# A change to a kernel

A Trainium2 kernel in Tile. Each change is traced through the code before it is run; then its result is given, and at the end why.

## The inputs

From the reference program:

~~~python
D_MODEL = 1024
BATCH = 1
SEQ = 256
DEPTH = 2
MLA_HEADS = 8
MLA_NOPE = 64
MLA_ROPE = 32
MLA_QK = MLA_NOPE + MLA_ROPE
MLA_V = 64
Q_LORA = 384
KV_LORA = 256
ROPE_THETA = 10000.0
Q_BLOCK = 128
MLA_WIDTH = MLA_HEADS * MLA_V
HG_HEADS = 4
HG_DK = 128
HG_DV = 128
HG_CHUNK = 32
HG_KW = HG_HEADS * HG_DK
HG_WIDTH = HG_HEADS * HG_DV
D_FF = -(-8 * D_MODEL // (3 * 256)) * 256
NORM_EPS = 1e-6
IN_SPLITS = (Q_LORA, KV_LORA, MLA_ROPE, HG_KW, HG_KW, HG_WIDTH, HG_WIDTH, D_MODEL, D_MODEL)
D_IN = sum(IN_SPLITS)
HEAD_DIM = 64
N_ATTN_HEADS = 8
N_KV_HEADS = 2
GQA_GROUP = N_ATTN_HEADS // N_KV_HEADS
ATTN_WIDTH = N_ATTN_HEADS * HEAD_DIM
KV_WIDTH = N_KV_HEADS * HEAD_DIM
ROPE_DIM = HEAD_DIM // 4
ROPE_THETA_2 = 500000.0
DILATED_PATTERNS = ((128, 1), (512, 4), (2048, 16))
ATTN_BLOCK = 128
SSM_HEAD_DIM = 64
SSM_HEADS = 16
SSM_INNER = SSM_HEADS * SSM_HEAD_DIM
SSM_GROUPS = 2
D_STATE = 128
CONV_WIDTH = 4
CHUNK = 128
CONV_CH = SSM_INNER + 2 * SSM_GROUPS * D_STATE
def setup_inputs(seed=0):
    out = dict(first_inputs(seed))
    for name, value in second_inputs(seed + 1).items():
        if name != "x":
            out[name + "_2"] = value
    return out
def setup_inputs(seed=0):
    import zlib
    import numpy as np
    out = dict(_drawn_inputs(seed))
    spreads = {}
    factors = {'mla_norm_cq': 8.0,
     'mla_norm_ckv': 8.0,
     'mla_q_norm': 8.0,
     'mla_k_norm': 8.0,
     'hg_out_norm': 3.833,
     'conv_b_2': 5.426,
     'ssm_norm_2': 14.013,
     'norm_ffn_2': 3.865,
     'final_norm_2': 8.146}
    for name, (base, spread) in spreads.items():
        noise = np.random.default_rng([zlib.crc32(name.encode()), seed]).standard_normal(out[name].shape)
        drawn = base * np.exp(spread * noise) if base else spread * noise
        out[name] = __import__('jax').numpy.asarray(drawn.astype(out[name].dtype))
    for name, factor in factors.items():
        out[name] = (out[name] * factor).astype(out[name].dtype)
    return out
~~~

## The kernel

This version passes the check below. Parts that the changes do not touch are left out, as marked.

~~~python
import math
from contextlib import ExitStack
import numpy as np
import concourse.bass as bass
import concourse.tile as tile
from concourse import mybir
from concourse._compat import with_exitstack
F32 = mybir.dt.float32
F32R = mybir.dt.float32r
I32 = mybir.dt.int32
U8 = mybir.dt.uint8
AF = mybir.ActivationFunctionType
ALU = mybir.AluOpType
AX = mybir.AxisListType
D = 1024
T = 256
P = 128
NC = D // P
DFF = 2816
NF = DFF // P
L = 2
NH = 8
EPS1 = 1e-6
EPS2 = 1e-5
RSQRT_SEED = 1597463007.0
NEG = -2.0 ** 99
QPERM = [0, 4, 1, 5, 2, 6, 3, 7]
LEVELS = (1, 2, 4, 8, 16)
def _cdiv(a, b):
    return -(-a // b)
def _unit(w, k0, kn, cols):
    blk = w[k0 * P:(k0 + kn) * P][:, cols]
    return np.ascontiguousarray(blk.reshape(kn, P, -1).transpose(1, 0, 2)).reshape(-1)
# ... lines 34 to 79 left out
def _plan_ffn(suffix, last):
# ... lines 81 to 84 left out
    if not last:
        for m in range(8):
            for k0 in (0, 11):
                u.append(("w_down" + suffix, k0, 11, r(128 * m, 128 * m + 128)))
    else:
        for h in range(2):
            for k0 in range(0, NF, 4):
                u.append(("w_down" + suffix, k0, min(4, NF - k0), r(512 * h, 512 * h + 512)))
    return u
def _plans():
    out = []
    for l in range(L):
        out.append((f"wa{l}", l, _plan_a()))
        out.append((f"fa{l}", l, _plan_ffn("", False)))
    for l in range(L):
        out.append((f"wb{l}", l, _plan_b()))
        out.append((f"fb{l}", l, _plan_ffn("_2", l == L - 1)))
    return out
def _usize(u):
    nm, k0, kn, cols = u
    return kn * len(cols) * (2 if isinstance(nm, tuple) else 1)
def _fm_cols():
    c, at = {}, 0
    def add(name, n):
        nonlocal at
        c[name] = (at, n)
        at += n
# ... lines 112 to 125 left out
    c, at = {}, 0
    def add(name, n):
        nonlocal at
        c[name] = (at, n)
        at += n
# ... lines 131 to 139 left out
def _const_cols():
    c, at = {}, 0
    def add(name, n):
        nonlocal at
        c[name] = (at, n)
        at += n
    add("ident", 128)
    add("triu", 128)
    add("ropec", 64)
    add("ropes", 64)
    add("invf", 8)
    return c, at
# ... lines 152 to 154 left out
    def put(name, v):
        o, w = cols[name]
        a[:, o:o + w] = np.asarray(v).reshape(P, w)
# ... lines 158 to 167 left out
    add = np.where(cnt > 0, np.log(np.maximum(cnt, 1).astype(np.float64)), NEG)
# ... lines 169 to 204 left out
    def put(name, v):
        o, w = cols[name]
        a[:, o:o + w] = v
    def fm(v):
        return v.reshape(-1, P).T
# ... lines 210 to 224 left out
    def swap(v):
        return np.concatenate([v[80:96], v[64:80]])
# ... lines 227 to 240 left out
def hybrid_stack_kernel(ctx: ExitStack, tc: tile.TileContext, A: dict, out: bass.AP,
                        stages=("a0", "a1", "b0", "b1"), final=True):
    nc = tc.nc
    V, S, G, PE = nc.vector, nc.scalar, nc.gpsimd, nc.tensor
    cp = ctx.enter_context(tc.tile_pool(name="cp", bufs=1))
    wp = ctx.enter_context(tc.tile_pool(name="wp", bufs=3))
    sp = ctx.enter_context(tc.tile_pool(name="sp", bufs=2))
    tp = ctx.enter_context(tc.tile_pool(name="tp", bufs=4))
    pm = ctx.enter_context(tc.tile_pool(name="pm", bufs=4, space=bass.MemoryType.PSUM))
    pq = ctx.enter_context(tc.tile_pool(name="pq", bufs=4, space=bass.MemoryType.PSUM))
    dp = ctx.enter_context(tc.tile_pool(name="dp", bufs=1, space=bass.MemoryType.DRAM))
    uid = [0]
    def nm(s):
        uid[0] += 1
        return f"{s}_{uid[0]}"
    def sb(tag, shape, dt=F32):
        return sp.tile(shape, dt, tag=tag, name=nm(tag), bufs=SLOTS[tag])
    def tiny(n, name="t"):
        return tp.tile([P, n], F32, tag=f"t{n}", name=nm(name), bufs=5 if n == 32 else 4 if n == 16 else 6)
    def psm():
        return pm.tile([P, 512], F32, tag="mm", name=nm("mm"))
    def psq(tag):
        return pq.tile([P, 512], F32, tag=tag, name=nm(tag), bufs=PSB[tag])
    WFB, WSB = 3, 6
    SLOTS = {"q": 4, "h": 4, "t": 4, "Z": 2, "Dm": 1, "sg": 1, "r": 8, "pr": 2, "PT": 2, "m": 2, "OF": 1, "hv": 2}
    PSB = {"at": 2, "rc": 2}
# ... lines 267 to 269 left out
    x = cp.tile([P, NC, T], F32, tag="x", name="x")
    pfm = cp.tile([P, nfm], F32, tag="pfm", name="pfm")
    prow = cp.tile([P, nrw], F32, tag="prow", name="prow")
    cst = cp.tile([P, ncs], F32, tag="cst", name="cst")
    hgm = cp.tile([P, len(LEVELS) + 1, P], U8, tag="hgm", name="hgm")
    pos_i = cp.tile([P, 2], I32, tag="pos", name="pos_i")
    ones = cp.tile([P, P], F32, tag="ones", name="ones")
# ... lines 277 to 284 left out
    G.tensor_copy(out=hgm, in_=hgi)
    nc.scalar.dma_start(out=pos_i, in_=A["pos"])
    V.memset(ones, 1.0)
    def fm(name, c=None):
        o, n = fmc[name]
        return pfm[:, o:o + n] if c is None else pfm[:, o + c:o + c + 1]
    def rw(name):
        o, n = rwc[name]
        return prow[:, o:o + n]
    def cs(name):
        o, n = csc[name]
        return cst[:, o:o + n]
    ident = cs("ident")
    triu = cs("triu")
    idr = cp.tile([P, P], F32R, tag="idr", name="idr")
    mskR = cp.tile([P, 896], F32R, tag="mskR", name="mskR")
    dilL = cp.tile([P, 384], F32R, tag="dilL", name="dilL")
    mst = sb("h", [P, 896])
    nc.scalar.dma_start(out=mst, in_=A["msk"])
    G.tensor_copy(out=idr, in_=ident)
    G.tensor_copy(out=mskR, in_=mst)
    G.tensor_tensor(out=dilL, in0=mst[:, 512:896], in1=mskR[:, 512:896].bitcast(F32), op=ALU.subtract)
    causR, caus1R, negR = mskR[:, 0:P], mskR[:, P:3 * P], mskR[:, 3 * P:4 * P]
    dil0R, dil1R = [mskR[:, 512:640], dilL[:, 0:P]], [mskR[:, 640:896], dilL[:, P:3 * P]]
    class Stream:
        def __init__(self, name, plan):
            self.ap, self.plan, self.i, self.off = A[name], plan, 0, 0
        def next(self):
            u = self.plan[self.i]
            n = _usize(u)
            kn = u[2]
            src = self.ap[self.off:self.off + P * n].rearrange("(p f) -> p f", p=P)
            per = n // kn
            res = []
            k = 0
            while k < kn:
                m = min(kn - k, 1024 // per)
                if kn - k - m == 1 and m > 1:
                    m = _cdiv(kn - k, 2)
                wf = wp.tile([P, 1024], F32, tag="wf", name=nm("wf"), bufs=WFB)
                wh = wp.tile([P, 1024], F32R, tag="wh", name=nm("wh"), bufs=WSB)
                wl = wp.tile([P, 1024], F32R, tag="wl", name=nm("wl"), bufs=WSB)
                c = m * per
                f = wf[:, :c]
                nc.sync.dma_start(out=f, in_=src[:, k * per:k * per + c])
                S.activation(wh[:, :c], f, AF.Copy)
                V.tensor_tensor(out=wl[:, :c], in0=f, in1=wh[:, :c].bitcast(F32), op=ALU.subtract)
                res.append((wh[:, :c].rearrange("p (k c) -> p k c", k=m),
                            wl[:, :c].rearrange("p (k c) -> p k c", k=m), m))
                k += m
            self.i += 1
            self.off += P * n
            return res
    streams = {n: Stream(n, p) for n, l, p in _plans()}
    def mm3(ps, sh, sl, mh, ml, start, stop):
        PE.matmul(ps, lhsT=sh, rhs=mh, start=start, stop=False)
        PE.matmul(ps, lhsT=sh, rhs=ml, start=False, stop=False)
        PE.matmul(ps, lhsT=sl, rhs=mh, start=False, stop=stop)
    def lin_fm(ps, units, c0, xh, xl):
        tot = sum(u[2] for u in units)
        k = 0
        for wh, wl, kn in units:
            for j in range(kn):
                mm3(ps, wh[:, j, c0:c0 + P], wl[:, j, c0:c0 + P], xh[k], xl[k], k == 0, k == tot - 1)
                k += 1
    def lin_tm(tiles, units, xh, xl, n, k0=0, first=True, last=True):
        tot = sum(u[2] for u in units)
        k = 0
        for wh, wl, kn in units:
            for j in range(kn):
                for t in range(2):
                    mm3(tiles[t], xh[k0 + k][:, t * P:t * P + P], xl[k0 + k][:, t * P:t * P + P],
                        wh[:, j, :n], wl[:, j, :n], first and k == 0, last and k == tot - 1)
                k += 1
    def rsqrt(src, n, scale, eps):
        v = tiny(n, "rv")
        y = tiny(n, "ry")
        a = tiny(n, "ra")
        V.tensor_scalar(out=v, in0=src, scalar1=scale, scalar2=eps, op0=ALU.mult, op1=ALU.add)
        V.tensor_scalar(out=y.bitcast(I32), in0=v.bitcast(I32), scalar1=-0.5, scalar2=RSQRT_SEED,
                        op0=ALU.mult, op1=ALU.add)
        for _ in range(3):
            V.tensor_tensor(out=a, in0=y, in1=y, op=ALU.mult)
            V.scalar_tensor_tensor(out=a, in0=a, scalar=-0.5, in1=v, op0=ALU.mult, op1=ALU.mult)
            V.scalar_tensor_tensor(out=y, in0=a, scalar=1.5, in1=y, op0=ALU.add, op1=ALU.mult)
        return y
    def split(dsth, dstl, src, scale=1.0):
        S.activation(dsth, src, AF.Copy if isinstance(scale, float) else AF.Identity, scale=scale)
        V.scalar_tensor_tensor(out=dstl, in0=src, scalar=scale, in1=dsth.bitcast(F32), op0=ALU.mult, op1=ALU.subtract)
    def norm_prep(gname, eps):
        xh = cp.tile([P, NC, T], F32R, tag="xh", name=nm("xh"))
        xl = cp.tile([P, NC, T], F32R, tag="xl", name=nm("xl"))
        for c in range(NC):
            split(xh[:, c], xl[:, c], x[:, c], fm(gname, c))
        ss = [psq("rc"), psq("rc")]
        for c in range(0, NC, 2):
            sq = sb("m", [P, 2, T])
# ... lines 382 to 390 left out
        dg = tp.tile([P, T], F32, tag="dg", name=nm("dg"), bufs=1)
        for t in range(2):
            V.tensor_scalar(out=dg[:, t * P:t * P + P], in0=ident, scalar1=r[:, t:t + 1], scalar2=None, op0=ALU.mult)
        pb = psq("rc")
        PE.matmul(pb[:, 0:T], lhsT=ones, rhs=dg, start=True, stop=True)
        rb = tp.tile([P, T], F32, tag="rb", name=nm("rb"), bufs=1)
        S.activation(rb, pb[:, 0:T], AF.Copy)
        return [xh[:, c] for c in range(NC)], [xl[:, c] for c in range(NC)], r, rb
    def rb2(rb):
        return rb.rearrange("p (o t) -> p o t", o=1).to_broadcast([P, 2, T])
    def transpose_split(src_of, nch, scale_of, ptags):
        hs, ls = [], []
        for c in range(0, nch, 2):
            ps = psq(ptags[c // 2 % len(ptags)]).rearrange("p (c t) -> p c t", c=2)
            m = min(2, nch - c)
            for j in range(m):
                for t in range(2):
                    PE.transpose(ps[:, j, t * P:t * P + P], src_of(c + j, t), ident)
            h = sb("r", [P, 2, T], F32R)
            l = sb("r", [P, 2, T], F32R)
            sc = [scale_of(c + j) for j in range(m)]
            if m == 2 and sc[0] is sc[1]:
                split(h, l, ps, sc[0])
            else:
                for j in range(m):
                    split(h[:, j], l[:, j], ps[:, j], sc[j])
            for j in range(m):
                hs.append(h[:, j])
                ls.append(l[:, j])
        return hs, ls
    def out_residual(st, hs, ls):
        for p in range(4):
            ps = psm().rearrange("p (m t) -> p m t", m=2)
            u = st.next()
            for m in range(2):
                lin_fm(ps[:, m], u, m * P, hs, ls)
            V.tensor_tensor(out=x[:, 2 * p:2 * p + 2], in0=x[:, 2 * p:2 * p + 2], in1=ps, op=ALU.add)
    def attention(units, qk, vs, maskR, out, kvh):
        for t, hs in units:
            n = t + 1
            nh = len(hs)
            ps = psq("at").rearrange("p (h k) -> p h k", h=nh)
            for i, m in enumerate(maskR[t]):
                PE.matmul(ps, lhsT=idr, rhs=m.rearrange("p (o k) -> p o k", o=1).to_broadcast([P, nh, n * P]),
                          start=i == 0, stop=False, skip_group_check=True)
            for h in range(nh):
                q, k = qk(hs[h], t)
                PE.matmul(ps[:, h], lhsT=q, rhs=k[:, 0:n * P], start=False, stop=True, skip_group_check=True)
            mx = tiny(nh, "mx")
            V.tensor_reduce(out=mx, in_=ps, axis=AX.X, op=ALU.max, negate=True)
            pr = sb("pr", [P, nh, n * P])
            for h in range(nh):
                S.activation(pr[:, h], ps[:, h], AF.Exp, bias=mx[:, h:h + 1])
            pt = psq("at").rearrange("p (h k) -> p h k", k=P)
            for i in range(4):
                PE.transpose(pt[:, i], pr.rearrange("p h (a k) -> p (h a) k", k=P)[:, i], ident)
            PT = sb("PT", [P, 4, P])
            S.activation(PT, pt, AF.Copy)
            po = psq("at")[:, 0:nh * 65].rearrange("p (h d) -> p h d", h=nh)
            for h in range(nh):
                for a in range(n):
                    PE.matmul(po[:, h], lhsT=PT[:, h * n + a], rhs=vs[a][:, kvh(hs[h])], start=a == 0, stop=a == n - 1)
            rs = tiny(nh, "rs")
            V.reciprocal(out=rs.rearrange("p (h o) -> p h o", o=1), in_=po[:, :, 64:65])
            step = hs[1] - hs[0]
            V.tensor_tensor(out=out[t][:, hs[0]:hs[-1] + 1:step], in0=po[:, :, 0:64],
                            in1=rs.rearrange("p (h o) -> p h o", o=1).to_broadcast([P, nh, 64]), op=ALU.mult)
    def hidden_slots():
        for tag in ("h", "t", "q"):
            for _ in range(4):
                s = sb(tag, [P, 2, 2, T], F32R)
                for j in range(2):
                    yield s[:, j]
    def ffn(st, gname, eps, last):
        xh, xl, r, rb = norm_prep(gname, eps)
        hh, hl = [], []
        slots = hidden_slots()
        for j in range(NF):
            u = st.next()
            ps = psm().rearrange("p (m t) -> p m t", m=2)
            for m in range(2):
# ... lines 472 to 477 left out
            if j % 2 == 0:
                h2, l2 = next(slots), next(slots)
            split(h2[:, j % 2], l2[:, j % 2], hid)
            hh.append(h2[:, j % 2])
            hl.append(l2[:, j % 2])
        if not last:
            for p in range(4):
                ps = psm().rearrange("p (m t) -> p m t", m=2)
                for m in range(2):
                    us = st.next() + st.next()
                    lin_fm(ps[:, m], us, 0, hh, hl)
                V.tensor_tensor(out=x[:, 2 * p:2 * p + 2], in0=x[:, 2 * p:2 * p + 2], in1=ps, op=ALU.add)
            return None
        pss = []
        for h in range(2):
# ... lines 493 to 495 left out
            for i in range(n):
                u = st.next()
                lin_tm(ps, u, hh, hl, 512, k0=k0, first=i == 0, last=i == n - 1)
                k0 += sum(v[2] for v in u)
# ... lines 500 to 506 left out
    def lower_bound():
        lbt = tp.tile([P, 9, 4], F32, tag="lbt", name="lbt", bufs=1)
        a0, a1 = fm("lb0"), fm("lb1")
        V.tensor_tensor(out=lbt[:, 0], in0=a0, in1=a1, op=ALU.max)
        V.tensor_tensor(out=lbt[:, 1], in0=a0, in1=lbt[:, 0], op=ALU.subtract)
        V.tensor_tensor(out=lbt[:, 2], in0=a1, in1=lbt[:, 0], op=ALU.subtract)
        S.activation(lbt[:, 1:3], lbt[:, 1:3], AF.Exp)
        V.tensor_tensor(out=lbt[:, 3], in0=lbt[:, 1], in1=lbt[:, 2], op=ALU.add)
        V.reciprocal(out=lbt[:, 3], in_=lbt[:, 3])
        V.tensor_tensor(out=lbt[:, 1], in0=lbt[:, 1], in1=lbt[:, 3], op=ALU.mult)
        V.tensor_tensor(out=lbt[:, 2], in0=lbt[:, 2], in1=lbt[:, 3], op=ALU.mult)
        V.tensor_tensor(out=lbt[:, 4], in0=lbt[:, 1], in1=lbt[:, 2], op=ALU.add)
        V.tensor_tensor(out=lbt[:, 4], in0=lbt[:, 4], in1=lbt[:, 1], op=ALU.subtract)
        V.tensor_scalar(out=lbt[:, 4], in0=lbt[:, 4], scalar1=0.0, scalar2=None, op0=ALU.max)
        V.tensor_scalar(out=lbt[:, 5], in0=lbt[:, 4], scalar1=-1.0, scalar2=1.0, op0=ALU.mult, op1=ALU.add)
        V.tensor_scalar(out=lbt[:, 6], in0=lbt[:, 5], scalar1=0.5, scalar2=None, op0=ALU.mult)
        V.tensor_tensor(out=lbt[:, 7], in0=lbt[:, 6], in1=lbt[:, 4], op=ALU.add)
        return lbt
    def layer_a(l):
# ... lines 526 to 529 left out
        gqk = tp.tile([P, 64], F32, tag="gqk", name=nm("gqk"), bufs=1)
        G.tensor_tensor(out=gqk, in0=rw(f"qn{l}")[:, :64], in1=rw(f"kn{l}")[:, :64], op=ALU.mult)
        tabs = []
        for g, gs in ((f"qn{l}", f"qsw{l}"), (f"kn{l}", f"ksw{l}")):
            ta = tp.tile([P, 2, 32], F32, tag="ta", name=nm("ta"), bufs=2)
            tb = tp.tile([P, 2, 32], F32, tag="tb", name=nm("tb"), bufs=2)
# ... lines 536 to 540 left out
        V.tensor_scalar(out=rhalf, in0=r, scalar1=0.5, scalar2=None, op0=ALU.mult)
        pcq = [psm(), psm()]
        lin_tm([p[:, :384] for p in pcq], st.next() + st.next(), xh, xl, 384)
        pkv = [psm(), psm()]
        lin_tm([p[:, :288] for p in pkv], st.next() + st.next(), xh, xl, 288)
        ssl = tiny(4, "ssl")
        kpe = tp.tile([P, 2, 32], F32, tag="kpe", name=nm("kpe"), bufs=1)
# ... lines 548 to 554 left out
        V.tensor_scalar(out=ssl[:, 0:2], in0=ssl[:, 0:2], scalar1=256.0 / 384.0, scalar2=None, op0=ALU.mult)
        rl = rsqrt(ssl, 4, 1.0 / 256, EPS1)
        for t in range(2):
# ... lines 558 to 560 left out
            V.tensor_scalar(out=c[:, 384:], in0=pkv[t][:, :256], scalar1=r[:, t:t + 1], scalar2=rl[:, 2 + t:3 + t],
                            op0=ALU.mult, op1=ALU.mult)
        ch, cl = transpose_split(lambda c, t: cn[t][:, c * P:c * P + P], 5,
                                 lambda c: fm(f"ncq{l}", c) if c < 3 else fm(f"nckv{l}", c - 3), ("at",))
        def pair_fm(dst):
            for p in range(2):
                ps = psm().rearrange("p (m t) -> p m t", m=2)
                u = st.next()
                for m in range(2):
                    lin_fm(ps[:, m], u, m * P, xh, xl)
                V.tensor_tensor(out=dst[:, 2 * p:2 * p + 2], in0=ps, in1=rb2(rb), op=ALU.mult)
        hf = sb("q", [P, 4, T])
        pair_fm(hf)
        PP = sb("h", [P, 4, T])
        SP = sb("h", [P, 4, T])
        kk = sb("h", [P, 4, T])
        S.activation(PP, hf, AF.Tanh, scale=0.5)
        S.activation(kk, hf, AF.Sigmoid, scale=-1.0)
        if l == 0:
            V.tensor_scalar(out=PP, in0=PP, scalar1=0.5, scalar2=0.5, op0=ALU.mult, op1=ALU.add)
        else:
            for c in range(4):
                V.tensor_scalar(out=PP[:, c], in0=PP[:, c], scalar1=lbt[:, 6, c:c + 1], scalar2=lbt[:, 7, c:c + 1],
# ... lines 584 to 587 left out
        av = [tp.tile([P, 8, 65], F32, tag="av", name=nm("av"), bufs=2) for _ in range(2)]
        ssh = tiny(32, "ssh")
        for t in range(2):
            G.memset(av[t][:, :, 64:65], 1.0)
        for hlf in range(2):
            ps = [psm(), psm()]
            lin_tm([p[:, :384] for p in ps], st.next(), ch, cl, 384)
            for t in range(2):
                S.activation(qs[t][:, 4 * hlf:4 * hlf + 4], ps[t][:, :384].rearrange("p (h d) -> p h d", h=4), AF.Copy)
        ps = [psm(), psm()]
        lin_tm(ps, st.next(), ch, cl, 512, k0=3)
        for t in range(2):
            S.activation(ks[t][:, :, 0:64], ps[t].rearrange("p (h d) -> p h d", h=8), AF.Copy)
        ps = [psm(), psm()]
        lin_tm(ps, st.next(), ch, cl, 512, k0=3)
        for t in range(2):
            S.activation(av[t][:, :, 0:64], ps[t].rearrange("p (h d) -> p h d", h=8), AF.Copy)
        ssp = tiny(2, "ssp")
        for t in range(2):
# ... lines 607 to 613 left out
            jk = tp.tile([P, 32], F32, tag="jk32", name=nm("jk"), bufs=2)
# ... lines 615 to 618 left out
            rt = tp.tile([P, 8, 32], F32, tag="rt", name=nm("rt"), bufs=1)
            G.tensor_tensor(out=rt[:, :, 0:16], in0=qs[t][:, :, 80:96],
                            in1=tb[:, t:t + 1, 0:16].to_broadcast([P, 8, 16]), op=ALU.mult)
            G.tensor_tensor(out=rt[:, :, 16:32], in0=qs[t][:, :, 64:80],
                            in1=tb[:, t:t + 1, 16:32].to_broadcast([P, 8, 16]), op=ALU.mult)
            G.tensor_tensor(out=qs[t][:, :, 64:96], in0=qs[t][:, :, 64:96],
                            in1=ta[:, t:t + 1].to_broadcast([P, 8, 32]), op=ALU.mult)
            G.tensor_tensor(out=qs[t][:, :, 64:96], in0=qs[t][:, :, 64:96], in1=rt, op=ALU.add)
            G.tensor_tensor(out=qs[t][:, :, 0:64], in0=qs[t][:, :, 0:64],
                            in1=gqk.rearrange("p (o d) -> p o d", o=1).to_broadcast([P, 8, 64]), op=ALU.mult)
            ta, tb = tabs[1]
            kr = tp.tile([P, 2, 32], F32, tag="kr", name=nm("kr"), bufs=1)
# ... lines 631 to 633 left out
            G.tensor_tensor(out=kr[:, 0], in0=kr[:, 0], in1=kr[:, 1], op=ALU.add)
            G.tensor_copy(out=ks[t][:, :, 64:96], in_=kr[:, 0:1].to_broadcast([P, 8, 32]))
        rh = rsqrt(ssh, 32, 1.0 / 96, EPS1)
        qT = [sb("t", [96, 4, T]) for _ in range(2)]
        kT = [sb("t", [96, 4, T]) for _ in range(2)]
        for t in range(2):
            for src, dst, o, sc in ((qs, qT, 0, 96.0 ** -0.5), (ks, kT, 16, 1.0)):
                V.tensor_tensor(out=src[t], in0=src[t],
                                in1=rh[:, o + 8 * t:o + 8 * t + 8].rearrange("p (h o) -> p h o", o=1).to_broadcast([P, 8, 96]),
                                op=ALU.mult)
                for hlf in range(2):
                    pst = psq("at").rearrange("p (h t) -> p h t", h=4)
                    for h in range(4):
                        PE.transpose(pst[0:96, h], src[t][:, 4 * hlf + h], ident)
                    S.activation(dst[hlf][:, :, t * P:t * P + P], pst[0:96], AF.Copy, scale=sc)
        qq = sb("h", [P, 4, T])
        pair_fm(qq)
        pv = [psm(), psm()]
        lin_tm(pv, st.next() + st.next(), xh, xl, 512)
        hv = [sb("hv", [P, 512]) for _ in range(2)]
        for t in range(2):
            S.activation(hv[t], pv[t], AF.Identity, scale=r[:, t:t + 1])
        ao4 = sb("sg", [P, 2, 8, 64])
        ao = [ao4[:, t] for t in range(2)]
        units = [(0, list(range(4 * g, 4 * g + 4))) for g in range(2)] + [(1, [2 * g, 2 * g + 1]) for g in range(4)]
        attention(units, lambda h, t: (qT[h // 4][:, h % 4, t * P:t * P + P], kT[h // 4][:, h % 4]), av,
                  ([causR], [caus1R]), ao, lambda h: h)
        oah, oal = transpose_split(lambda c, t: ao[t].rearrange("p h d -> p (h d)")[:, c * P:c * P + P], 4, lambda c: 1.0, ("at",))
        Dm = sb("Dm", [P, 2, 4, P])
        G.memset(Dm, 0.0)
        Dv = Dm.rearrange("p b h t -> p (b h) t")
        OF = sb("OF", [P, 4, P])
        for b in range(2):
            ps = psq("rc").rearrange("p (h t) -> p h t", h=4)
            for h in range(4):
                PE.matmul(ps[:, h], lhsT=kk[:, h, b * P:b * P + P], rhs=qq[:, h, b * P:b * P + P], start=True, stop=True)
            V.copy_predicated(out=Dm[:, b], mask=hgm[:, 5:6].to_broadcast([P, 4, P]), data=ps)
        for h in (1, 2, 4, 8, 16, 32, 64, 128):
            n2 = T // (2 * h)
            def hv4(z):
                return z.rearrange("p c (n a h) -> p (c n) a h", a=2, h=h)
            PPv, SPv, qv, kv = hv4(PP), hv4(SP), hv4(qq), hv4(kk)
            Z = sb("Z", [P, 4, T])
            Zv = hv4(Z)
            V.tensor_tensor(out=Zv[:, :, 1], in0=qv[:, :, 1], in1=PPv[:, :, 1], op=ALU.mult)
            if h == 1:
                G.tensor_copy(out=Zv[:, :, 0], in_=kv[:, :, 0])
            else:
                V.tensor_tensor(out=Zv[:, :, 0], in0=kv[:, :, 0], in1=SPv[:, :, 0], op=ALU.mult)
            if h < 128:
                if h == 1:
                    G.tensor_copy(out=SPv[:, :, 0], in_=PPv[:, :, 1])
                    G.memset(SPv[:, :, 1], 1.0)
                else:
                    V.tensor_tensor(out=SPv[:, :, 0], in0=SPv[:, :, 0],
                                    in1=PPv[:, :, 1, h - 1:h].to_broadcast([P, 4 * n2, h]), op=ALU.mult)
                V.tensor_tensor(out=PPv[:, :, 1], in0=PPv[:, :, 1],
                                in1=PPv[:, :, 0, h - 1:h].to_broadcast([P, 4 * n2, h]), op=ALU.mult)
                ps = psq("rc").rearrange("p (g t) -> p g t", g=8)
                for b in range(2):
                    for hd in range(4):
# ... lines 695 to 697 left out
                if h <= 16:
                    li = LEVELS.index(h)
                    mk = hgm[:, li, 0:64].rearrange("p (o n h) -> p o n h", o=1, h=h).to_broadcast([P, 8, 64 // h, h])
                    V.copy_predicated(out=Dv.rearrange("p g (n a h) -> p g n a h", a=2, h=h)[:, :, :, 1],
                                      mask=mk, data=ps.rearrange("p g (n h) -> p g n h", h=h))
                else:
                    for n in range(64 // h):
                        o = n * 2 * h
                        S.activation(Dv[o:o + h, :, o + h:o + 2 * h], ps[o:o + h, :, n * h:n * h + h], AF.Copy)
            else:
                ps = psq("rc").rearrange("p (h t) -> p h t", h=4)
                for hd in range(4):
                    PE.matmul(ps[:, hd], lhsT=Z[:, hd, 0:P], rhs=Z[:, hd, P:T], start=True, stop=True)
                S.activation(OF, ps, AF.Copy)
        ssr = tiny(8, "ssr")
        rr = tiny(8, "rr")
        po = []
        for t in range(2):
            ps = psq("rc")
            for hd in range(4):
                o = ps[:, hd * P:hd * P + P]
                if t == 0:
                    PE.matmul(o, lhsT=Dm[:, 0, hd], rhs=hv[0][:, hd * P:hd * P + P], start=True, stop=True)
                else:
                    PE.matmul(o, lhsT=OF[:, hd], rhs=hv[0][:, hd * P:hd * P + P], start=True, stop=False)
                    PE.matmul(o, lhsT=Dm[:, 1, hd], rhs=hv[1][:, hd * P:hd * P + P], start=False, stop=True)
            sq = sb("m", [P, 4, P])
            S.activation(sq, ps.rearrange("p (h d) -> p h d", h=4), AF.Square)
            V.tensor_reduce(out=ssr[:, 4 * t:4 * t + 4], in_=sq, axis=AX.X, op=ALU.add)
            po.append(ps)
        r0 = rsqrt(ssr, 8, 1.0 / P, EPS1)
        for t in range(2):
# ... lines 730 to 732 left out
        for which in range(2):
            for t in range(2):
                th[which, t] = sb("q", [P, D])
            for hlf in range(2):
                ps = [psm(), psm()]
                lin_tm(ps, st.next() + st.next(), xh, xl, 512)
                for t in range(2):
                    S.activation(th[which, t][:, 512 * hlf:512 * hlf + 512], ps[t], AF.Tanh, scale=rhalf[:, t:t + 1])
        pg = [psm(), psm()]
        lin_tm(pg, st.next() + st.next(), xh, xl, 512)
        sg = sb("sg", [P, 2, 512])
        for t in range(2):
            S.activation(sg[:, t], pg[t], AF.Tanh, scale=rhalf[:, t:t + 1])
            V.scalar_tensor_tensor(out=sg[:, t], in0=sg[:, t], scalar=1.0, in1=pg[t], op0=ALU.add, op1=ALU.mult)
        for t in range(2):
            for hd in range(4):
                sl = slice(hd * P, hd * P + P)
                V.scalar_tensor_tensor(out=sg[:, t, sl], in0=po[t][:, sl], scalar=rr[:, 4 * t + hd:4 * t + hd + 1],
                                       in1=sg[:, t, sl], op0=ALU.mult, op1=ALU.mult)
        hgn = fm(f"hgn{l}", 0)
        obh, obl = transpose_split(lambda c, t: sg[:, t, c * P:c * P + P], 4, lambda c: hgn, ("rc",))
        for which, (oh, ol) in enumerate(((oah, oal), (obh, obl))):
            for hlf in range(2):
                ps = [psm(), psm()]
# ... lines 757 to 766 left out
    def rotary_tables():
        pf = tiny(2, "pf")
        V.tensor_copy(out=pf, in_=pos_i)
        ang = tp.tile([P, 2, 8], F32, tag="ang", name="ang", bufs=1)
        for t in range(2):
            V.tensor_scalar(out=ang[:, t], in0=cs("invf"), scalar1=pf[:, t:t + 1], scalar2=None, op0=ALU.mult)
        two_pi = 2.0 * math.pi
        c1 = 6.28125
# ... lines 775 to 777 left out
        ta = cp.tile([P, 2, 16], F32, tag="rota", name="rota")
        tb = cp.tile([P, 2, 16], F32, tag="rotb", name="rotb")
        res = []
        for shift in (0.0, math.pi / 2):
            k = tp.tile([P, 2, 8], F32, tag="rk", name=nm("rk"), bufs=2)
            rr = tp.tile([P, 2, 8], F32, tag="rr", name=nm("rr"), bufs=2)
# ... lines 784 to 791 left out
            pl = 3.1415925
            V.tensor_scalar(out=rr, in0=rr, scalar1=pl, scalar2=-pl, op0=ALU.min, op1=ALU.max)
            S.activation(rr, rr, AF.Sin)
            res.append(rr)
        si, co = res
        V.tensor_copy(out=ta[:, :, 0:8], in_=co)
        V.tensor_copy(out=ta[:, :, 8:16], in_=co)
        V.tensor_scalar(out=tb[:, :, 0:8], in0=si, scalar1=-1.0, scalar2=None, op0=ALU.mult)
        V.tensor_copy(out=tb[:, :, 8:16], in_=si)
        return ta, tb
    def layer_b(l, rot):
# ... lines 803 to 806 left out
        V.tensor_scalar(out=rhalf, in0=r, scalar1=0.5, scalar2=None, op0=ALU.mult)
        pk = [psm(), psm()]
        lin_tm([p[:, :272] for p in pk], st.next() + st.next(), xh, xl, 272)
        pqq = [psm(), psm()]
        lin_tm(pqq, st.next() + st.next(), xh, xl, 512)
        dtt = tp.tile([P, 2, 16], F32, tag="dtt", name=nm("dtt"), bufs=1)
        aq, ak, av = [], [], []
        def rotate(z, n, t):
            t2 = tp.tile([P, 8, 16], F32, tag="rt2", name=nm("rt2"), bufs=1)
            G.tensor_tensor(out=t2[:, :n, 0:8], in0=z[:, :, 8:16], in1=rotb[:, t:t + 1, 0:8].to_broadcast([P, n, 8]), op=ALU.mult)
            G.tensor_tensor(out=t2[:, :n, 8:16], in0=z[:, :, 0:8], in1=rotb[:, t:t + 1, 8:16].to_broadcast([P, n, 8]), op=ALU.mult)
            G.tensor_tensor(out=z[:, :, 0:16], in0=z[:, :, 0:16], in1=rota[:, t:t + 1].to_broadcast([P, n, 16]), op=ALU.mult)
            G.tensor_tensor(out=z[:, :, 0:16], in0=z[:, :, 0:16], in1=t2[:, :n], op=ALU.add)
        for t in range(2):
            rt = r[:, t:t + 1]
            V.scalar_tensor_tensor(out=dtt[:, t], in0=pk[t][:, 256:272], scalar=rt, in1=rw(f"dtb{l}"), op0=ALU.mult, op1=ALU.add)
            kt = tp.tile([P, 2, 64], F32, tag="akt", name=nm("akt"), bufs=2)
            S.activation(kt.rearrange("p h d -> p (h d)"), pk[t][:, 0:128], AF.Identity, scale=rt)
            vt = tp.tile([P, 8, 65], F32, tag="av", name=nm("avb"), bufs=2)
# ... lines 826 to 828 left out
            ak.append(kt.rearrange("p h d -> p (h d)"))
            av.append(vt)
        aqt = sb("q", [P, 2, 8, 64])
        for t in range(2):
# ... lines 833 to 842 left out
        S.activation(e, e, AF.Exp, scale=-1.0)
        V.tensor_scalar(out=sgm, in0=e, scalar1=2.0, scalar2=None, op0=ALU.add)
        V.reciprocal(out=sgm, in_=sgm)
        V.tensor_tensor(out=sgm, in0=sgm, in1=e, op=ALU.mult)
        V.tensor_tensor(out=z2, in0=sgm, in1=sgm, op=ALU.mult)
        V.tensor_scalar(out=pol, in0=z2, scalar1=2.0 / 17, scalar2=None, op0=ALU.mult)
        for kf in (15, 13, 11, 9, 7, 5, 3):
            V.scalar_tensor_tensor(out=pol, in0=pol, scalar=2.0 / kf, in1=z2, op0=ALU.add, op1=ALU.mult)
        V.scalar_tensor_tensor(out=pol, in0=pol, scalar=2.0, in1=sgm, op0=ALU.add, op1=ALU.mult)
        V.scalar_tensor_tensor(out=dv, in0=dv, scalar=0.0, in1=pol, op0=ALU.max, op1=ALU.add)
        an = tiny(16, "an")
        S.activation(an, rw(f"alog{l}"), AF.Exp)
        aa = tp.tile([P, 2, 16], F32, tag="aa", name=nm("aa"), bufs=1)
        for t in range(2):
            V.scalar_tensor_tensor(out=aa[:, t], in0=dtt[:, t], scalar=-1.0, in1=an, op0=ALU.mult, op1=ALU.mult)
        psa = psq("rc")
        PE.matmul(psa[:, 0:32], lhsT=triu, rhs=aa.rearrange("p t h -> p (t h)"), start=True, stop=True)
        PE.matmul(psa[:, 32:48], lhsT=ones, rhs=aa[:, 0], start=True, stop=True)
        acs = tp.tile([P, 2, 16], F32, tag="acs", name=nm("acs"), bufs=1)
        S.activation(acs.rearrange("p t h -> p (t h)"), psa[:, 0:32], AF.Copy)
        ea1 = tiny(16, "ea1")
        S.activation(ea1, psa[:, 16:32], AF.Exp)
        dec = tiny(16, "dec")
        V.tensor_tensor(out=dec, in0=psa[:, 32:48], in1=acs[:, 0], op=ALU.subtract)
        S.activation(dec, dec, AF.Exp)
        pT = psq("rc")
        PE.transpose(pT[0:32, 0:P], acs.rearrange("p t h -> p (t h)"), ident)
        arow = tp.tile([32, P], F32, tag="arow", name=nm("arow"), bufs=1)
        S.activation(arow, pT[0:32, 0:P], AF.Copy)
        ad = dp.tile([32, P], F32, tag="ad", name=nm("ad"), bufs=1)
        nc.sync.dma_start(out=ad, in_=arow)
        decay = []
        for t in range(2):
            for h0 in range(0, 16, 4):
                E = sb("r", [P, 4, P])
                nc.sync.dma_start(out=E, in_=ad[16 * t + h0:16 * t + h0 + 4].partition_broadcast(P))
                for h in range(4):
                    G.tensor_scalar(out=E[:, h], in0=E[:, h], scalar1=acs[:, t, h0 + h:h0 + h + 1], scalar2=0.0,
                                    op0=ALU.subtract, op1=ALU.min)
                S.activation(E, E, AF.Exp)
                decay.append(E)
        def bc(ap, g0, n, w):
            return ap[:, g0:g0 + n].rearrange("p (h o) -> p h o", o=1).to_broadcast([P, n, w])
        qT = sb("t", [P, 4, T])
        kT = sb("OF", [P, T])
        ps = psq("at")
        for t in range(2):
            PE.transpose(ps[:, t * P:t * P + P], ak[t], ident)
        S.activation(kT, ps[:, 0:T], AF.Copy)
        for t in range(2):
            ps = psq("at").rearrange("p (c k) -> p c k", c=4)
            for c in range(4):
                PE.transpose(ps[:, c], aq[t][:, c * P:c * P + P], ident)
            S.activation(qT[:, :, t * P:t * P + P], ps, AF.Copy, scale=0.125)
        ao4 = sb("sg", [P, 2, 8, 64])
        ao = [ao4[:, t] for t in range(2)]
        units = [(0, [0, 2, 4, 6]), (0, [1, 3, 5, 7]), (1, [0, 2]), (1, [4, 6]), (1, [1, 3]), (1, [5, 7])]
        def qk(i, t):
            h0 = (i % 2) * 64
            return qT[h0:h0 + 64, i // 2, t * P:t * P + P], kT[h0:h0 + 64]
        attention(units, qk, av, (dil0R, dil1R), ao, lambda i: i % 2)
        mh, ml = transpose_split(lambda c, t: ao[t].rearrange("p h d -> p (h d)")[:, c * P:c * P + P], 4, lambda c: 1.0, ("at",))
        cwo, cbo = fmc[f"convw{l}"][0], fmc[f"convb{l}"][0]
        wh2 = tp.tile([P, 60], F32, tag="wh2", name=nm("wh2"), bufs=1)
        G.tensor_scalar(out=wh2, in0=pfm[:, cwo:cwo + 60], scalar1=0.5, scalar2=None, op0=ALU.mult)
        conv = {}
        for i, p in enumerate((4, 5, 0, 1, 2, 3)):
            if i % 2 == 0:
                c4 = sb("t", [P, 2, 2, T])
            ps = psm().rearrange("p (m t) -> p m t", m=2)
            u = st.next()
            for m in range(2):
                lin_fm(ps[:, m], u, m * P, xh, xl)
            xp = sb("Z", [P, 2, T + 4])
            G.memset(xp[:, :, 0:3], 0.0)
            V.tensor_tensor(out=xp[:, :, 3:T + 3], in0=ps, in1=rb2(rb), op=ALU.mult)
            cv = c4[:, i % 2]
            for m in range(2):
                c = 2 * p + m
                w = lambda j: wh2[:, 4 * c + j:4 * c + j + 1]
                S.activation(cv[:, m], xp[:, m, 0:T], AF.Identity, scale=w(0), bias=wh2[:, 48 + c:49 + c])
                for j in range(1, 4):
                    V.scalar_tensor_tensor(out=cv[:, m], in0=xp[:, m, j:j + T], scalar=w(j), in1=cv[:, m],
                                           op0=ALU.mult, op1=ALU.add)
            tz = sb("m", [P, 2, T])
            S.activation(tz, cv, AF.Tanh)
            V.scalar_tensor_tensor(out=cv, in0=tz, scalar=1.0, in1=cv, op0=ALU.add, op1=ALU.mult)
            conv[p] = cv
        Bm, Cm = conv[4], conv[5]
        xsT = [sb("h", [P, D]) for _ in range(2)]
        xg = [sb("h", [P, D]) for _ in range(2)]
        for t in range(2):
            for g in range(2):
                ps = psq("rc").rearrange("p (c k) -> p c k", c=4)
                for c in range(4):
                    PE.transpose(ps[:, c], conv[2 * g + c // 2][:, c % 2, t * P:t * P + P], ident)
                S.activation(xsT[t][:, 512 * g:512 * g + 512], ps.rearrange("p c k -> p (c k)"), AF.Copy)
            xv3 = xsT[t].rearrange("p (h d) -> p h d", d=64)
            V.tensor_tensor(out=xg[t].rearrange("p (h d) -> p h d", d=64), in0=xv3, in1=bc(dtt[:, t], 0, 16, 64), op=ALU.mult)
            G.tensor_tensor(out=xv3, in0=xv3, in1=bc(rw(f"dsk{l}"), 0, 16, 64), op=ALU.mult)
        xgd = sb("q", [P, D])
        G.tensor_tensor(out=xgd.rearrange("p (h d) -> p h d", d=64), in0=xg[0].rearrange("p (h d) -> p h d", d=64),
                        in1=bc(dec, 0, 16, 64), op=ALU.mult)
        cb3 = sb("Dm", [P, 3, 2, P])
        cbs = []
        for i, (a, b) in enumerate(((0, 0), (1, 1), (0, 1))):
            ps = psq("rc")
            for g in range(2):
                PE.matmul(ps[:, g * P:g * P + P], lhsT=Bm[:, g, a * P:a * P + P], rhs=Cm[:, g, b * P:b * P + P], start=True, stop=True)
            cb = cb3[:, i]
            psv = ps[:, 0:T].rearrange("p (g t) -> p g t", g=2)
            if i < 2:
                V.tensor_tensor(out=cb, in0=psv, in1=triu.rearrange("p (o t) -> p o t", o=1).to_broadcast([P, 2, P]), op=ALU.mult)
            else:
                S.activation(cb, psv, AF.Copy)
            cbs.append(cb)
        for t in range(2):
            for g in range(2):
                py = psq("rc")
                for q4 in range(2):
                    h0 = 8 * g + 4 * q4
                    E = decay[4 * t + 2 * g + q4]
                    V.tensor_tensor(out=E, in0=E, in1=cbs[t][:, g:g + 1].to_broadcast([P, 4, P]), op=ALU.mult)
                    for h in range(4):
                        o = (4 * q4 + h) * 64
                        PE.matmul(py[:, o:o + 64], lhsT=E[:, h], rhs=xg[t][:, (h0 + h) * 64:(h0 + h) * 64 + 64], start=True, stop=True)
                sl = slice(512 * g, 512 * g + 512)
                yt = xsT[t][:, sl]
                V.tensor_tensor(out=yt, in0=yt, in1=py, op=ALU.add)
                if t == 1:
                    pf = psq("rc")
                    PE.matmul(pf, lhsT=cbs[2][:, g], rhs=xgd[:, sl], start=True, stop=True)
                    tmp = sb("hv", [P, 8, 64])
                    V.tensor_tensor(out=tmp, in0=pf.rearrange("p (h d) -> p h d", d=64), in1=bc(ea1, 8 * g, 8, 64), op=ALU.mult)
                    G.tensor_tensor(out=yt, in0=yt, in1=tmp.rearrange("p h d -> p (h d)"), op=ALU.add)
        sz = [sb("q", [P, D]) for _ in range(2)]
        for hlf in range(2):
            ps = [psm(), psm()]
            lin_tm(ps, st.next() + st.next(), xh, xl, 512)
            for t in range(2):
                z = sz[t][:, 512 * hlf:512 * hlf + 512]
                S.activation(z, ps[t], AF.Tanh, scale=rhalf[:, t:t + 1])
                V.scalar_tensor_tensor(out=z, in0=z, scalar=1.0, in1=ps[t], op0=ALU.add, op1=ALU.mult)
        out_residual(st, mh, ml)
        sss = tiny(4, "sss")
        for t in range(2):
            for g in range(2):
                sl = slice(512 * g, 512 * g + 512)
                yt = xsT[t][:, sl]
                V.scalar_tensor_tensor(out=yt, in0=yt, scalar=rhalf[:, t:t + 1], in1=sz[t][:, sl], op0=ALU.mult, op1=ALU.mult)
                jk = sb("hv", [P, 512])
                S.activation(jk, yt, AF.Square, accum_out=sss[:, 2 * t + g:2 * t + g + 1])
        rs = rsqrt(sss, 4, 1.0 / 512, EPS2)
        for t in range(2):
            for g in range(2):
                sl = slice(512 * g, 512 * g + 512)
                V.tensor_scalar(out=xsT[t][:, sl], in0=xsT[t][:, sl], scalar1=rs[:, 2 * t + g:2 * t + g + 1], scalar2=None, op0=ALU.mult)
        yh, yl = transpose_split(lambda c, t: xsT[t][:, c * P:c * P + P], 8, lambda c: fm(f"ssmn{l}", c), ("at", "rc"))
        out_residual(st, yh, yl)
        return ffn(streams[f"fb{l}"], f"nffn_b{l}", EPS2, l == L - 1)
    pss = None
    rot = None
    for sname in stages:
        l = int(sname[1])
        if sname[0] == "a":
            layer_a(l)
        else:
            if rot is None:
                rot = rotary_tables()
# ... lines 1012 to 1022 left out
    V.tensor_tensor(out=sso[:, 0:2], in0=sso[:, 0:2], in1=sso[:, 2:4], op=ALU.add)
# ... lines 1024 to 1030 left out
def kernel(**inputs):
    import concourse.bacc as _bacc
    from concourse.bass_utils import run_bass_kernel_spmd as _run
    nc = _bacc.Bacc("TRN2", target_bir_lowering=False, num_devices=1)
    arrays = {f"in_{k}": np.ascontiguousarray(v) for k, v in host_layout(inputs).items()}
    A = {k[3:]: nc.dram_tensor(k, v.shape, mybir.dt.from_np(v.dtype), kind="ExternalInput").ap() for k, v in arrays.items()}
    out = nc.dram_tensor("out_0", (T, D), F32, kind="ExternalOutput").ap()
    with tile.TileContext(nc, schedule_with_timeline_sim=True) as tc:
        hybrid_stack_kernel(tc, A, out)
    r = _run(nc, [arrays], core_ids=[0])
    return r.results[0]["out_0"].reshape(1, T, D)
~~~

## The check

Each version is built for the chip and then run in the instruction-level simulator with its race detector on. The run must end, and the outputs must be finite and agree with the reference within bounds. A version can fail by a data race, a semaphore race, a deadlock, NaN or inf, wrong values, a read of memory that it has not written, or a refusal by the build. The simulator fills memory that was never written with NaN and refuses most reads of bytes that still belong to an earlier tile. Tile gives a tile its slot at its first write; tiles of one tag take their slots in the order in which the code first writes them, while other ready work may be reordered; a deadlock over slots is found when the kernel is built.

## Change 1, to the kernel above

~~~diff
--- before.py
+++ after.py
@@ -1,3 +1,4 @@
+import itertools
 import math
 from contextlib import ExitStack
 import numpy as np
@@ -425,11 +426,12 @@
             for m in range(2):
                 lin_fm(ps[:, m], u, m * P, hs, ls)
             V.tensor_tensor(out=x[:, 2 * p:2 * p + 2], in0=x[:, 2 * p:2 * p + 2], in1=ps, op=ALU.add)
-    def attention(units, qk, vs, maskR, out, kvh):
-        for t, hs in units:
+    def attention(units, qk, vs, maskR, out, kvh, tags):
+        for u, (t, hs) in enumerate(units):
             n = t + 1
             nh = len(hs)
-            ps = psq("at").rearrange("p (h k) -> p h k", h=nh)
+            tag = tags[u % len(tags)]
+            ps = psq(tag).rearrange("p (h k) -> p h k", h=nh)
             for i, m in enumerate(maskR[t]):
                 PE.matmul(ps, lhsT=idr, rhs=m.rearrange("p (o k) -> p o k", o=1).to_broadcast([P, nh, n * P]),
                           start=i == 0, stop=False, skip_group_check=True)
@@ -441,12 +443,12 @@
             pr = sb("pr", [P, nh, n * P])
             for h in range(nh):
                 S.activation(pr[:, h], ps[:, h], AF.Exp, bias=mx[:, h:h + 1])
-            pt = psq("at").rearrange("p (h k) -> p h k", k=P)
+            pt = psq(tag).rearrange("p (h k) -> p h k", k=P)
             for i in range(4):
                 PE.transpose(pt[:, i], pr.rearrange("p h (a k) -> p (h a) k", k=P)[:, i], ident)
             PT = sb("PT", [P, 4, P])
             S.activation(PT, pt, AF.Copy)
-            po = psq("at")[:, 0:nh * 65].rearrange("p (h d) -> p h d", h=nh)
+            po = psq(tag)[:, 0:nh * 65].rearrange("p (h d) -> p h d", h=nh)
             for h in range(nh):
                 for a in range(n):
                     PE.matmul(po[:, h], lhsT=PT[:, h * n + a], rhs=vs[a][:, kvh(hs[h])], start=a == 0, stop=a == n - 1)
@@ -657,7 +659,7 @@
         ao = [ao4[:, t] for t in range(2)]
         units = [(0, list(range(4 * g, 4 * g + 4))) for g in range(2)] + [(1, [2 * g, 2 * g + 1]) for g in range(4)]
         attention(units, lambda h, t: (qT[h // 4][:, h % 4, t * P:t * P + P], kT[h // 4][:, h % 4]), av,
-                  ([causR], [caus1R]), ao, lambda h: h)
+                  ([causR], [caus1R]), ao, lambda h: h, ("at",))
         oah, oal = transpose_split(lambda c, t: ao[t].rearrange("p h d -> p (h d)")[:, c * P:c * P + P], 4, lambda c: 1.0, ("at",))
         Dm = sb("Dm", [P, 2, 4, P])
         G.memset(Dm, 0.0)
@@ -865,6 +867,8 @@
         dec = tiny(16, "dec")
         V.tensor_tensor(out=dec, in0=psa[:, 32:48], in1=acs[:, 0], op=ALU.subtract)
         S.activation(dec, dec, AF.Exp)
+        def bc(ap, g0, n, w):
+            return ap[:, g0:g0 + n].rearrange("p (h o) -> p h o", o=1).to_broadcast([P, n, w])
         pT = psq("rc")
         PE.transpose(pT[0:32, 0:P], acs.rearrange("p t h -> p (t h)"), ident)
         arow = tp.tile([32, P], F32, tag="arow", name=nm("arow"), bufs=1)
@@ -872,17 +876,15 @@
         ad = dp.tile([32, P], F32, tag="ad", name=nm("ad"), bufs=1)
         nc.sync.dma_start(out=ad, in_=arow)
         decay = []
+        neg4 = negR.bitcast(F32).rearrange("p (o t) -> p o t", o=1).to_broadcast([P, 4, P])
         for t in range(2):
             for h0 in range(0, 16, 4):
                 E = sb("r", [P, 4, P])
                 nc.sync.dma_start(out=E, in_=ad[16 * t + h0:16 * t + h0 + 4].partition_broadcast(P))
-                for h in range(4):
-                    G.tensor_scalar(out=E[:, h], in0=E[:, h], scalar1=acs[:, t, h0 + h:h0 + h + 1], scalar2=0.0,
-                                    op0=ALU.subtract, op1=ALU.min)
+                G.tensor_tensor(out=E, in0=E, in1=bc(acs[:, t], h0, 4, P), op=ALU.subtract)
+                G.tensor_tensor(out=E, in0=E, in1=neg4, op=ALU.add)
                 S.activation(E, E, AF.Exp)
                 decay.append(E)
-        def bc(ap, g0, n, w):
-            return ap[:, g0:g0 + n].rearrange("p (h o) -> p h o", o=1).to_broadcast([P, n, w])
         qT = sb("t", [P, 4, T])
         kT = sb("OF", [P, T])
         ps = psq("at")
@@ -900,8 +902,7 @@
         def qk(i, t):
             h0 = (i % 2) * 64
             return qT[h0:h0 + 64, i // 2, t * P:t * P + P], kT[h0:h0 + 64]
-        attention(units, qk, av, (dil0R, dil1R), ao, lambda i: i % 2)
-        mh, ml = transpose_split(lambda c, t: ao[t].rearrange("p h d -> p (h d)")[:, c * P:c * P + P], 4, lambda c: 1.0, ("at",))
+        attention(units, qk, av, (dil0R, dil1R), ao, lambda i: i % 2, ("at", "rc"))
         cwo, cbo = fmc[f"convw{l}"][0], fmc[f"convb{l}"][0]
         wh2 = tp.tile([P, 60], F32, tag="wh2", name=nm("wh2"), bufs=1)
         G.tensor_scalar(out=wh2, in0=pfm[:, cwo:cwo + 60], scalar1=0.5, scalar2=None, op0=ALU.mult)
@@ -929,11 +930,12 @@
             V.scalar_tensor_tensor(out=cv, in0=tz, scalar=1.0, in1=cv, op0=ALU.add, op1=ALU.mult)
             conv[p] = cv
         Bm, Cm = conv[4], conv[5]
+        both = itertools.cycle(("at", "rc"))
         xsT = [sb("h", [P, D]) for _ in range(2)]
         xg = [sb("h", [P, D]) for _ in range(2)]
         for t in range(2):
             for g in range(2):
-                ps = psq("rc").rearrange("p (c k) -> p c k", c=4)
+                ps = psq(next(both)).rearrange("p (c k) -> p c k", c=4)
                 for c in range(4):
                     PE.transpose(ps[:, c], conv[2 * g + c // 2][:, c % 2, t * P:t * P + P], ident)
                 S.activation(xsT[t][:, 512 * g:512 * g + 512], ps.rearrange("p c k -> p (c k)"), AF.Copy)
@@ -946,19 +948,15 @@
         cb3 = sb("Dm", [P, 3, 2, P])
         cbs = []
         for i, (a, b) in enumerate(((0, 0), (1, 1), (0, 1))):
-            ps = psq("rc")
+            ps = psq(next(both))
             for g in range(2):
                 PE.matmul(ps[:, g * P:g * P + P], lhsT=Bm[:, g, a * P:a * P + P], rhs=Cm[:, g, b * P:b * P + P], start=True, stop=True)
             cb = cb3[:, i]
-            psv = ps[:, 0:T].rearrange("p (g t) -> p g t", g=2)
-            if i < 2:
-                V.tensor_tensor(out=cb, in0=psv, in1=triu.rearrange("p (o t) -> p o t", o=1).to_broadcast([P, 2, P]), op=ALU.mult)
-            else:
-                S.activation(cb, psv, AF.Copy)
+            S.activation(cb.rearrange("p g t -> p (g t)"), ps[:, 0:T], AF.Copy)
             cbs.append(cb)
         for t in range(2):
             for g in range(2):
-                py = psq("rc")
+                py = psq(next(both))
                 for q4 in range(2):
                     h0 = 8 * g + 4 * q4
                     E = decay[4 * t + 2 * g + q4]
@@ -970,7 +968,7 @@
                 yt = xsT[t][:, sl]
                 V.tensor_tensor(out=yt, in0=yt, in1=py, op=ALU.add)
                 if t == 1:
-                    pf = psq("rc")
+                    pf = psq(next(both))
                     PE.matmul(pf, lhsT=cbs[2][:, g], rhs=xgd[:, sl], start=True, stop=True)
                     tmp = sb("hv", [P, 8, 64])
                     V.tensor_tensor(out=tmp, in0=pf.rearrange("p (h d) -> p h d", d=64), in1=bc(ea1, 8 * g, 8, 64), op=ALU.mult)
@@ -983,6 +981,7 @@
                 z = sz[t][:, 512 * hlf:512 * hlf + 512]
                 S.activation(z, ps[t], AF.Tanh, scale=rhalf[:, t:t + 1])
                 V.scalar_tensor_tensor(out=z, in0=z, scalar=1.0, in1=ps[t], op0=ALU.add, op1=ALU.mult)
+        mh, ml = transpose_split(lambda c, t: ao[t].rearrange("p h d -> p (h d)")[:, c * P:c * P + P], 4, lambda c: 1.0, ("at",))
         out_residual(st, mh, ml)
         sss = tiny(4, "sss")
         for t in range(2):
~~~

### Trace

1. The hunks, in order.
- Imports: `itertools`.
- `attention` signature and loop: a `tags` argument, `enumerate`, and `psq(tag)` for `ps`, `pt` and `po`. PSUM tags "at" and "rc", two banks each.
- Layer A call: passes `("at",)`.
- `bc` is defined earlier in `layer_b`, with the same text.
- Decay: four `G.tensor_scalar` per tile become two `G.tensor_tensor` over [128,4,128]. `neg4` views `negR`, columns 384:512 of `mskR`.
- Layer B call: `("at", "rc")`; its `transpose_split` into `mh, ml` leaves this place.
- `both` alternates the tags for the `xsT` transposes, the three `cbs` products, `py` and `pf`.
- `cbs`: the triangular multiply goes; all three become ScalarE copies.
- `mh, ml` are now made just before `out_residual(st, mh, ml)`. This concerns tags "r" and "sg".

2. Names and shapes in `attention`. `for u, (t, hs) in enumerate(units)` binds `u`, which nothing else in that function uses. Both callers supply seven arguments. Layer A has `tags[u % 1]`, always "at", so its allocation sequence is unchanged. `itertools` is imported and `next(both)` is called only inside `layer_b` after `both` exists. The old name `psv` has no remaining reader. These close.

3. Slots in the layer B attention. Units 0, 2, 4 use "at" and 1, 3, 5 use "rc". For unit 0, `ps` takes one "at" bank, `pt` the other, and `po` needs the `ps` bank. The `ps` readers are the max reduction and the `AF.Exp` activations, and these precede `pt`, whose input is `pr`. So `po` waits only on earlier work. Unit 2's `ps` takes the bank of `pt`, whose reader is `S.activation(PT, pt, AF.Copy)`, also earlier.
   Unit 1 does the same on "rc". What holds "rc" before it? `psa` is read for `acs`, `ea1` and `dec`, and `pT` for `arow`; all of these come earlier in the code and need nothing from attention. `pr` and `PT` each have two slots, and each is read out within its unit. The last trip, unit 5, follows the same pattern. No cycle of slots appears.

4. PSUM accumulation on the new banks. The mask matmul has `start=i == 0` over the whole `ps` view: 4·128 or 2·256 fp32, exactly one 2 KiB bank. Then `PE.matmul(ps[:, h], ..., start=False` adds on bits set by that write. The Trainium skill's PSUM page says a first_mm clears the bits of the whole bank over the written quadrants. Could a start on "rc" clear a group open on "at"? The two tags own different banks, and the total is 4 + 2 + 2 = 8 banks as before. Within `po`, each head's group finishes its `a` loop before the next head's start, so only completed data has its bits cleared. This closes.

5. The decay arithmetic. `bc(acs[:, t], h0, 4, P)` slices [128,16] to [128,4], makes it [128,4,1], and broadcasts it to [128,4,128]. For head h it gives `acs[s, t, h0+h]` on partition s, the same scalar that the old `scalar1` read. `in0=E` minus `in1` keeps the sign. At t=0, h0=0 the DMA brings rows 0:4 of `ad`; at t=1, h0=12 it brings rows 28:32. These match the slices of `acs`.
   Both instructions run on GpSimd with SBUF operands only. The in-place output has the same access pattern as in0, so each element is read where it is written. The second instruction reads what the first wrote, and Tile orders that dependency; `S.activation(E, E, AF.Exp)` follows both.

6. Is `neg4` legal and written? `mskR` is filled by `G.tensor_copy(out=mskR, in_=mst)` over all 896 columns, after the DMA of `A["msk"]`. The existing `dilL` line already reads `mskR[:, 512:896].bitcast(F32)` as a GpSimd input, so the view form exists and has been written. `.rearrange("p (o t) -> p o t", o=1).to_broadcast` is the shape idiom already used for masks. The slice is 128 wide, hence [128,1,128] to [128,4,128]. No unwritten byte is read.

7. Does the mask do the work of both removed lines? The decay tile has s on partitions and the query time on the free axis: `lhsT=E[:, h]` contracts s. The old code clamped with `min` 0 and multiplied `cb` by `triu`, which keeps time ≥ s. The new code needs `negR` to be 0 there and very negative where time < s.
   On the kept side `aa` is non-positive (`scalar=-1.0` times `an`, an exponential, times a non-negative `dtt`), so its cumulative sum does not rise; the difference is at most rounding above zero and the lost clamp is immaterial. On the other side a positive difference plus −2^99 stays hugely negative, and exp gives 0. That power of two has no mantissa bits to lose in F32R. The same `Exp` already sees such sums in attention.

8. Are the contents of `negR` known? The host lines in `_consts` that fill `msk` are left out. In the printed kernel `negR` is unpacked but has no reader before this change, so the passing result does not test it. It cannot be simply `causR`, which has query on partitions and would be the transposed triangle. It is a separate block, [128,128], placed beside the causal ones. Attention never needs a whole masked block: for t=0 it has `n = 1` and for t=1 it uses `caus1R`. A block kept separate fits a strictly lower triangle for this decay, but the printed lines do not prove it. This remains the residual doubt.

9. The removed `triu` on `cbs`. `S.activation(cb.rearrange("p g t -> p (g t)"), ps[:, 0:T], AF.Copy)` writes 256 contiguous elements into `cb3[:, i]`, and the PSUM columns g·128 to g·128+127 map to group g. For i=0 and 1 the unmasked product is finite, and E is zero where masked, so the product in `E * cbs[t]` is zero. For i=2 no mask was applied before, and `cbs[2]` is used alone with `xgd`. Correct, given step 7.

10. The cycle `both`. Sequence: transposes at, rc, at, rc; `cbs` at, rc, at; `py` rc at (t,g)=(0,0) and at for (0,1); for t=1, `py` rc, `pf` at, twice. Each tile is read by its own copy, add or multiply before a third of its tag is required. At (1,1) `py` takes "rc" after the `py` of (0,0), with (1,0)'s still allowed in the other slot. `tmp` on "hv" has two slots and a GpSimd reader nearby. This closes without a wait on later code.

11. The moved `transpose_split`. "r" has eight slots and `decay` fills all eight. The split needs four "r" tiles. Previously their first writes preceded in code the `py` reads that free the first E tiles; now those reads come first, so the dependence is easier. Then `yh, yl` take eight: four find the remaining E slots, also read, and four wait for `out_residual(st, mh, ml)`, which precedes them.
    Does `ao` survive? `ao4` holds the single "sg" slot; no printed line in `layer_b` writes "sg" between attention and the move. The weight stream order is untouched, because the split calls no `st.next()`: `sz` units still come before the residual's.

12. Weighing. Slots, banks, shapes and order all close on printed lines. The riskiest new access is the `neg4` read: its bytes are written by the `mskR` copy, while their pattern is in unprinted host lines. If that pattern were wrong, the result could be wrong values or inf. The arrangement points to a mask made for this use, and no printed line shows a fault. The forecast is a pass.

Verdict before the run: it passes the check (chance of passing: 83 in 100).

### Result

The version passed the check.

## Why change 1 passed

A near version deadlocked:

~~~text
DeadlockException: Deadlock detected!
Tile r_1592_9407 (needed by I-9409, InstActivation from kernel.py::373) is waiting for a slot of tag 'r' of pool 'sp' (bufs=8); all of that tag's slots are held by r_1535_9185, r_1536_9190, r_1537_9195, r_1538_9200, r_1539_9205, r_1540_9210, r_1541_9215, r_1542_9220.
Tile at_1659_9879 (needed by I-9880, InstMatmult from kernel.py::941) is waiting for a slot of tag 'at' of pool 'pq' (bufs=2); all of that tag's slots are held by at_1591_9402, at_1594_9411.
Tile Z_2251_13637 (needed by I-13638, InstMemset from kernel.py::919) is waiting for a slot of tag 'Z' of pool 'sp' (bufs=2); all of that tag's slots are held by Z_2232_13486, Z_2241_13561.
[cut]
~~~

From that version to this one:

~~~diff
--- before.py
+++ after.py
@@ -904,5 +904,4 @@
             return qT[h0:h0 + 64, i // 2, t * P:t * P + P], kT[h0:h0 + 64]
         attention(units, qk, av, (dil0R, dil1R), ao, lambda i: i % 2, ("at", "rc"))
-        mh, ml = transpose_split(lambda c, t: ao[t].rearrange("p h d -> p (h d)")[:, c * P:c * P + P], 4, lambda c: 1.0, ("at",))
         cwo, cbo = fmc[f"convw{l}"][0], fmc[f"convb{l}"][0]
         wh2 = tp.tile([P, 60], F32, tag="wh2", name=nm("wh2"), bufs=1)
@@ -983,4 +982,5 @@
                 S.activation(z, ps[t], AF.Tanh, scale=rhalf[:, t:t + 1])
                 V.scalar_tensor_tensor(out=z, in0=z, scalar=1.0, in1=ps[t], op0=ALU.add, op1=ALU.mult)
+        mh, ml = transpose_split(lambda c, t: ao[t].rearrange("p h d -> p (h d)")[:, c * P:c * P + P], 4, lambda c: 1.0, ("at",))
         out_residual(st, mh, ml)
         sss = tiny(4, "sss")
~~~

The place most likely to break was the move of `mh, ml = transpose_split(...)` together with the alternation `both = itertools.cycle(("at", "rc"))`.

Eight `decay` tiles fill all eight slots of "r" until the `py` matmuls have read them. In the near version the split stood right after `attention`, so its two "at" tiles were written first and needed "r" slots to be evacuated. The message shows this: `r_1592_9407` waits on eight held "r" tiles, likely the eight `E`, and `at_1659_9879` waits on `at_1591_9402` and `at_1594_9411`, likely the split's two PSUM tiles. The instruction that needs `at_1659_9879` is likely the `PE.transpose` that fills `xsT`. So "r" waits for `py`, `py` needs `xg`, `xg` needs `xsT`, `xsT` needs "at", and "at" waits for "r". The rule is the message's: a tile waits for a slot of its tag, here in a ring.

In the passing version the split comes after every `py`, so its first "r" writes wait only on earlier reads. The kernel before change 1 also had the early split, but its `xsT`, `cbs`, `py` and `pf` tiles all came from `psq("rc")`, so the ring was open there. The "Z" line is likely a consequence; the output is cut.

On a chip. No chip run of this version is shown, and a pass in the simulator leaves that open.

The trace in hindsight. The forecast was right. Step 11 decided it: it counts eight "r" slots filled by `decay` and puts the split after the reads that free them. It calls the dependence only "easier" and does not see that the new use of "at" in step 10 would close a ring with the early split; the near run shows that. Steps 7 to 9 rested on the unprinted contents of `negR`, and step 7 also on left-out lines for `dtt`, as step 8 admits in part. The pass settles that this mask and the lost `min` keep the outputs within bounds for the check's inputs. Step 12 ranked that mask as the riskiest point; the slot order was the tighter one.

To carry over. When a change lets code between a tile's first write and its release draw on a second PSUM tag, check whether an earlier tile of that tag is waiting on a slot which only that code frees.
